# A change to a kernel

A Trainium2 kernel in raw Bass. Each change is traced through the code before it is run; then its result is given, and at the end why.

## The inputs

From the reference program:

~~~python
D_MODEL = 1024
BATCH = 1
SEQ = 256
DEPTH = 1
GRID_W = 64
CTX_LEN = 256
N_Q_HEADS = 8
N_KV_HEADS = 2
HEAD_DIM = 64
GROUP = N_Q_HEADS // N_KV_HEADS
ATTN_DIM = N_Q_HEADS * HEAD_DIM
KV_DIM = N_KV_HEADS * HEAD_DIM
CONV_DIM = D_MODEL - ATTN_DIM
MIX_DIM = ATTN_DIM + CONV_DIM
CONV_K = 3
OFF_K = ATTN_DIM
OFF_V = OFF_K + KV_DIM
OFF_B = OFF_V + KV_DIM
OFF_C = OFF_B + CONV_DIM
OFF_U = OFF_C + CONV_DIM
MIX_IN_DIM = OFF_U + CONV_DIM
D_FF = 2816
N_MOD = 9
ROPE_THETA = 10000.0
Q_BLOCK = 128
ATTN_SCALE = HEAD_DIM ** -0.5
EPS = 1e-6
A_GROUPS = 4
A_GROUP_DIM = 128
A_WIDTH = A_GROUPS * A_GROUP_DIM
CHUNK = 128
N_HEADS = 4
HEAD_DIM_2 = 128
B_WIDTH = N_HEADS * HEAD_DIM_2
KV_LATENT = 256
ROT_DIM = HEAD_DIM_2 // 4
IDX_HEADS = 4
IDX_DIM = 64
IDX_ROT = IDX_DIM // 4
TOPK_MAX = 256
ROPE_THETA_2 = 500000.0
N_BRANCHES = 2
PEER_HEADS = 8
PEER_KEY_DIM = 256
PEER_HALF = PEER_KEY_DIM // 2
N_KEYS = 128
N_EXPERTS = N_KEYS * N_KEYS
PEER_TOPK = 16
PEER_BLOCK = 128
def setup_inputs(seed=0):
    out = dict(first_inputs(seed))
    for name, value in second_inputs(seed + 1).items():
        if name != "x":
            out[name + "_2"] = value
    return out
def setup_inputs(seed=0):
    import zlib
    import numpy as np
    out = dict(_drawn_inputs(seed))
    spreads = {}
    factors = {'norm_ffn1': 3.909,
     'q_norm': 5.591,
     'k_norm': 5.942,
     'attn_out_norm': 3.184,
     'conv_out_norm': 3.26,
     'norm_ffn2': 3.898,
     'norm1_g_2': 2.845,
     'v_norm_g_2': 26.821,
     'v_norm_b_2': 25.757,
     'kv_norm_g_2': 8.0,
     'q_norm_g_2': 8.0,
     'k_norm_g_2': 8.0,
     'norm2_g_2': 37.784,
     'spatial_b_2': 3.754}
    for name, (base, spread) in spreads.items():
        noise = np.random.default_rng([zlib.crc32(name.encode()), seed]).standard_normal(out[name].shape)
        drawn = base * np.exp(spread * noise) if base else spread * noise
        out[name] = __import__('jax').numpy.asarray(drawn.astype(out[name].dtype))
    for name, factor in factors.items():
        out[name] = (out[name] * factor).astype(out[name].dtype)
    return out
~~~

## The kernel

This version passes the check below. Parts that the changes do not touch are left out, as marked.

~~~python
from contextlib import ExitStack
import numpy as np
import concourse.bass as bass
from concourse import mybir
F32 = mybir.dt.float32
U32 = mybir.dt.uint32
I32 = mybir.dt.int32
FR = mybir.dt.float32r
ALU = mybir.AluOpType
ACT = mybir.ActivationFunctionType
AX = mybir.AxisListType.X
EPS = 1e-6
BIG = 1e30
NS = 8
NSP = 4
AHEAD = 3
CV = {}
CVN = 0
for _n, _w in [("c2", 16), ("b_ada", 72), ("g_ffn1", 8), ("g_mix", 8), ("g_ffn2", 8), ("g_fin", 8),
               ("g_n1", 8), ("g_n2", 8), ("conv", 12), ("con", 4),
               ("kvn", 2), ("qn2", 1), ("kn2", 1)]:
    CV[_n] = (CVN, CVN + _w)
    CVN += _w
KC = {}
KCN = 0
for _n, _w in [("ident", 128), ("ones", 128), ("perm2", 128), ("perm3", 128), ("both", 128), ("perm4", 128),
               ("cosn", 128), ("sinn", 128), ("gqk", 256), ("cap", 512), ("iota", 16), ("inv2", 1), ("inv3", 1)]:
    KC[_n] = (KCN, KCN + _w)
# ... lines 29 to 35 left out
class Tally:
    def __init__(self, sem, step=1):
        self.sem, self.step, self.n, self.value, self.counted = sem, step, 0, {}, False
    def to(self, *name):
        self.n += 1
        self.value[name] = self.n * self.step
        return self.sem, self.step
    def also(self, *name):
        self.value[name] = self.n * self.step
    def at(self, *name):
        return self.sem, self.value[name] if self.counted else self.value.get(name, self.step)
# ... lines 47 to 51 left out
    def wait_ge(self, sem, value):
        if self.met.get(sem.name, 0) < value:
            self.met[sem.name] = value
            self.e.wait_ge(sem, value)
# ... lines 56 to 60 left out
class Banks:
    def __init__(self):
        self.of = {}
        self.restart()
    def restart(self):
        self.turn, self.held, self.use, self.i = list(range(6)), set(), {}, 0
    def order(self, turn):
        self.turn, self.i = list(turn), 0
    def take(self, key):
        while True:
            b = self.turn[self.i % len(self.turn)]
            self.i += 1
            if b not in self.held:
# ... lines 74 to 80 stand in the diff
GROUPS = (range(0, 3), range(3, 6), range(6, 8))
def outs(st_, rn):
    if (st_, rn) == ("f1", 1):
        return ([(d, 0, 512) for d in range(JOINT)] + [(d, 0, 256) for d in range(JOINT, 8)]
                + [(d, 256, 512) for d in range(JOINT, 8)])
    return [(d, 0, 512 if st_ == "f1" else 256) for d in range(8)]
def mix_order():
    out = [("proj", "q", c) for c in range(4)] + [("copy", "q"), ("proj", "kv", 0), ("rope", "q", 0), ("rope", "q", 1)]
# ... lines 89 to 158 left out
def peer_order(early, late):
# ... lines 160 to 169 left out
    def more():
        if work:
            out.append(work.pop(0))
            if out[-1][3] == 3:
                routed.add(out[-1][1:3])
# ... lines 175 to 180 left out
        times, before = use.get(n, (0, None))
        buf[t, k] = n, times + 1, before
        use[n] = times + 1, (t, k)
    for c in range(128):
        t, k0 = divmod(2 * c, 128)
        while (t, k0 // 16) not in routed:
            more()
        out.append(("gather", t, k0))
# ... lines 189 to 195 stand in the diff
    out.append(("finish", 1))
    return out, buf
def program(nc, T, out, dbg=None):
    ctx = ExitStack()
    with ctx:
# ... lines 201 to 204 left out
        mm, ac, dv, po = (Tally(sem(n)) for n in ("pe_group", "act_result", "dve_result", "pool_result"))
        s_hi, s_lo = sem("high_part"), sem("low_part")
        s_w = [sem(f"weights_in{i}") for i in range(NS)]
        s_a = [sem(f"ada_rows_in{i}") for i in range(3)]
        s_c, s_c2, s_c3, s_sb = (sem(n) for n in ("vectors_in", "gating_consts_in", "consts_in", "c_rows_in"))
        s_x = [sem("x_in0"), sem("x_in1")]
        s_uk, s_k, s_out, s_aon = sem("wuk_wuv_in"), sem("subkeys_in"), sem("out_stored"), sem("attn_out_gain_in")
        tallies = (mm, ac, dv, po)
        banks = Banks()
        psum = [ctx.enter_context(nc.psum_tensor(f"ps{i}", [128, 512], F32)) for i in range(8)]
        ring = sb("ring", [128, NS, 1024])
        with ExitStack() as once:
            WR, HR, AR = (once.enter_context(nc.sbuf_tensor(n, [128, w], FR))
                          for n, w in (("WR", 8192), ("HR", 8192), ("AR", 11264)))
        WF, HF, AA = (sb(n, [128, w]) for n, w in (("WF", 8192), ("HF", 8192), ("AF", 11264)))
        WS = WR[:, :].rearrange("p (s h c) -> p s h c", s=NSP, h=2)
        Hs = HR[:, :].rearrange("p (h k t) -> p h k t", h=2, k=8)
        XT = sb("XT", [128, 8, 512])
        AB = sb("AB", [128, 6144])
# ... lines 224 to 229 left out
        kc = sb("kc", [128, KCN])
        M = sb("M", [128, 72, 2])
# ... lines 232 to 239 left out
        def K(n):
            return kc[:, KC[n][0]:KC[n][1]]
        def Hp(k, a, b_):
            return Hs[:, 0, k, a:b_], Hs[:, 1, k, a:b_]
        def sq(a, b_):
            return sqf[:, 256 * a:256 * b_]
        def R(a, b_):
            return Rf[:, 256 * a:256 * b_]
        scv = sc2[:, :].rearrange("p (k s) -> p k s", k=8)
        sbc = AB[:, 0:2048].rearrange("p (s k) -> p s k", s=2)
        junk = AB[:, 2048:3072]
        BA = C("b_ada")
# ... lines 252 to 273 left out
        MXR = AR[:, 0:4096].rearrange("p (h k t) -> p h k t", h=2, k=8)
# ... lines 275 to 325 left out
        gate = AB[:, 4352:4608].rearrange("p (a b) -> p a b", a=2)
        av = AB[:, 4608:4864].rearrange("p (a b) -> p a b", a=2)
        D = AB[:, 4864:5888].rearrange("p (s c) -> p s c", s=8)
        at = [8192]
# ... lines 330 to 346 left out
        ijf = take(2, 16)
        oh = take(512)
        isel = take(2, 16)
# ... lines 350 to 358 stand in the diff
        def tile(src, nk, cols, *key):
            at_, parts = 0, []
            while at_ < nk:
                n = min(8, nk - at_)
                parts.append((len(W), at_, n))
                W.append((src[:, at_ * cols:(at_ + n) * cols], n, cols))
# ... lines 365 to 369 left out
                    tile(T[win][j], 8, 128, st_, "gate", j)
                    tile(T[win][22 + j], 8, 128, st_, "up", j)
# ... lines 372 to 375 left out
        ffn_tiles("f1", "f1i", "f1o", F1)
# ... lines 377 to 388 left out
        for s in SEC:
            if s[0] == "proj" and s[1] == "vA":
                tile(T["w2v"][s[2]], 2, 512, "vA", s[2])
            elif s[0] == "proj":
                src = T[s[1]][s[2]] if s[1] in ("wa", "wb") else T["w2"][base2[s[1]] + s[2]]
                tile(src, 8, 128, s[1], s[2])
        for d in range(8):
            tile(T["wo"][d], 8, 128, "wo", d)
        for s in PEER:
            if s[0] == "queries":
# ... lines 399 to 404 stand in the diff
        def halves(m):
            _, nk, cols = W[m]
            return [WS[:, m % NSP, h, 0:nk * cols].rearrange("p (k c) -> p k c", k=nk) for h in range(2)]
        def landed(r):
            return s_w[r % NS], 16 * (r // NS + 1)
        def emptied(key):
            t = ac if ("ps",) + key in ac.value else dv
# ... lines 412 to 420 stand in the diff
        def relu_of(i, p):
            return P2[:, p, :] if i else relu[:, p, :]
        def tensor_program(e):
            q = Once(e)
            banks.restart()
            def bank(*key):
                b, before = banks.take(key)
# ... lines 428 to 433 stand in the diff
                return e.matmul(o, l[1], r[0], start=False, stop=last)
            def project(key, rhs, N, ready):
                o = bank(*key)[:, 0:N]
                n = len(rhs)
                for m, k0, nk in TILES[key]:
                    q.wait_ge(s_lo, m + 1)
                    wh, wl = halves(m)
# ... lines 441 to 445 left out
                mm.also(*key)
            def total(key, N, lhs, part, summed, rest=None, rest_in=None):
                o = bank(*key)[:, 0:N]
                q.wait_ge(*summed)
                x = e.matmul(o, K(lhs), part, start=True, stop=rest is None)
                if rest is not None:
                    q.wait_ge(*rest_in)
# ... lines 453 to 472 stand in the diff
                    if st_ == "f2":
                        for ks in (range(0, 6), range(6, 8)):
                            for w in ("gate", "up"):
                                m = last_tile(st_, w, 0)
                                o = (bank(st_, w, 0) if ks[0] == 0 else bank_of(st_, w, 0))[:, 0:258]
                                q.wait_ge(s_lo, m + 1)
                                wh, wl = halves(m)
                                for k in ks:
                                    q.wait_ge(*dv.at("mo", "raw", k))
                                    x = three(o, (wh[:, k, :], wl[:, k, :]), (raw[0][:, k, :], raw[1][:, k, :]), k == 0, k == 7)
                                if ks[0]:
                                    x.then_inc(*mm.to("w", m))
                                    mm.also(st_, w, 0)
# ... lines 486 to 491 stand in the diff
                                project((st_, w, j), [(raw[0][:, k, :], raw[1][:, k, :]) for k in range(8)], 258,
                                        lambda k: dv.at("mo", "raw", k))
                    for d, a, z in outs(st_, rn):
                        project((st_, "out", rn, d, a), [(Ar[:, 0, k, a:z], Ar[:, 1, k, a:z]) for k in range(len(js))], z - a,
                                lambda k: dv.at(st_, "act", js[k]))
                        if (rn, d, a) == (1, JOINT, 256):
# ... lines 498 to 504 stand in the diff
                    nk, n = (2, 512) if w == "q" else (4, 256)
                    if c == 0:
                        for b in range(2):
                            bank(w, b)
                            banks.held.add(banks.of[w, b])
                    m = last_tile(w, c)
                    q.wait_ge(s_lo, m + 1)
                    wh, wl = halves(m)
# ... lines 513 to 576 left out
                elif s[0] == "out":
                    _, w, c = s
# ... lines 579 to 732 left out
            for ks in (range(0, 6), range(6, 8)):
                for d in range(2):
# ... lines 735 to 737 left out
                    wh, wl = halves(m)
# ... lines 739 to 748 left out
            for s in PEER:
# ... lines 750 to 761 left out
                elif s[0] == "route" and s[3] == 0:
                    _, t_, hd, _ = s
# ... lines 764 to 771 left out
                elif s[0] in ("turn_h", "turn_y"):
                    _, t_, h = s
                    o = bank(*s)
                    for k in range(4):
                        kk = 4 * h + k
                        q.wait_ge(*(ac.at("hf", kk) if s[0] == "turn_h" else dv.at("x2", kk)))
                        src = hF[:, kk, :] if s[0] == "turn_h" else xs[kk]
                        x = e.transpose(o[:, 128 * k:128 * k + 128], src[:, 128 * t_:128 * t_ + 128], K("ident"))
                    x.then_inc(*mm.to(*s))
                elif s[0] == "second":
                    _, t_, k0 = s
                    ab = 6 - 2 * t_
                    for k in (k0, k0 + 1):
                        n, times, _ = GB[t_, k]
                        if k == 0:
                            for b in (ab, ab + 1):
                                q.wait_ge(*emptied(banks.use[b]))
# ... lines 789 to 797 left out
        def scalar_program(e):
            q = Once(e)
            done = [0]
            def hi(upto):
                while done[0] < min(upto + 1, NW):
# ... lines 803 to 812 stand in the diff
                q.wait_ge(*mm.at(*key))
                e.copy(dst, src).then_inc(*ac.to("ps", *key))
                ac.also(*key)
# ... lines 816 to 818 left out
            def shifted(key, k, f, ns, sh):
                for s in range(ns):
                    a = slice(256 * s, 256 * s + 256)
                    q.wait_ge(*dv.at(key, "f", k, s))
                    e.activation(Hp(k, a.start, a.stop)[0], F[:, f, a], ACT.Identity, bias=sh[:, s:s + 1]).then_inc(
# ... lines 824 to 844 stand in the diff
                        hi_for(st_, "up", j)
                        if st_ == "f2":
                            q.wait_ge(*dv.at("shift", "gate", j))
                            e.activation(raw_gate(j), raw_gate(j), ACT.Silu, bias=raw_shift(j, 0)).then_inc(*ac.to("silu", j))
                            continue
                        q.wait_ge(*mm.at(st_, "gate", j))
                        if j >= 2:
                            q.wait_ge(*dv.at(st_, "act", j - 2))
                        e.activation(sg[:, j % 2, 0:N], bank_of(st_, "gate", j)[:, 0:N], ACT.Silu).then_inc(
# ... lines 854 to 858 left out
            def squares(key, k, src, ready, first, via):
# ... lines 860 to 864 left out
                e.activation(first if k == 0 else via[0](k), src, ACT.Square).then_inc(*ac.to("sq", key, k))
# ... lines 866 to 893 left out
            for s in MIX:
                if s[0] == "proj":
                    _, w, j = s
# ... lines 897 to 1079 left out
            for s in PEER:
# ... lines 1081 to 1087 left out
                elif s[0] == "route":
                    _, t_, hd, p = s
# ... lines 1090 to 1104 left out
                elif s[0] in ("turn_h", "turn_y"):
                    _, t_, h = s
                    if s[0] == "turn_y":
                        q.wait_ge(*mm.at("row", 0, NE - 1))
# ... lines 1109 to 1112 left out
                    else:
                        e.copy(yN[:, t_, 512 * h:512 * h + 512], bank_of(*s)[:, :]).then_inc(*ac.to("ps", *s))
                    ac.also(*s)
                elif s[0] == "second":
                    _, t_, k0 = s
                    for ks in alone(t_, k0):
                        w_ = av[:, t_, ks[0]:ks[-1] + 1]
                        q.wait_ge(*dv.at("dot", t_, ks[-1]))
                        e.activation(w_, w_, ACT.Gelu_apprx_tanh).then_inc(*ac.to("gelu", t_, ks[0]))
                        q.wait_ge(*dv.at("gate", t_, k0 // 16))
                        q.wait_ge(*ac.now())
                        for k in ks:
                            e.activation(av[:, t_, k:k + 1], av[:, t_, k:k + 1], ACT.Copy,
                                         scale=gate[:, t_, k:k + 1]).then_inc(*ac.to("weight", t_, k))
                        for k in ks:
                            if nd >= 8:
                                q.wait_ge(*mm.at("row", *divmod(nd - 8, 128)))
                            q.wait_ge(*ac.at("weight", t_, k))
                            e.activation(D[:, nd % 8, :], K("ident"), ACT.Copy, scale=av[:, t_, k:k + 1]).then_inc(
                                *ac.to("diag", t_, k))
# ... lines 1133 to 1146 stand in the diff
            def ada_row(i, src, n):
                for s in range(n):
                    o = src if s == n - 1 else junk
                    if o is junk and junked:
                        q.wait_ge(*junked[0])
                    e.tensor_tensor_reduce(o, src, sbc[:, s, :], 1.0, 0.0, ALU.mult, ALU.add,
                                           Mr[:, i, s:s + 1]).then_inc(*dv.to("ada row", i, s))
                    if o is junk:
                        junked[:] = [dv.now()]
            def ada_rows(n):
                for _ in range(n):
# ... lines 1158 to 1161 left out
                    which, j = divmod(i, 8)
# ... lines 1163 to 1165 left out
                    ada_row(i, AB[:, 3072 + 1024 * s_:4096 + 1024 * s_], n_)
                    dv.also("ada used", i)
                    if j == 7:
                        q.wait_ge(*dv.now())
                        e.tensor_tensor(M[:, 8 * which:8 * which + 8, 0:n_], Mr[:, 8 * which:8 * which + 8, 0:n_],
# ... lines 1171 to 1180 stand in the diff
                    q.wait_ge(*dv.now())
                    e.tensor_scalar(M[:, 8 * ch + j, :], Mr[:, 8 * ch + j, :], BA[:, 8 * ch + j:8 * ch + j + 1], None,
                                    ALU.add).then_inc(*dv.to("M", ch, j))
            def recip(key, r, N, inv, mul=None):
                q.wait_ge(*mm.at("rms", *key))
                src = bank_of("rms", *key)[:, 0:N]
                if mul is None:
                    e.tensor_scalar(r, src, inv, EPS, ALU.mult, ALU.add).then_inc(*dv.to("ps", "rms", *key))
                else:
                    q.wait_ge(*dv.now())
                    e.scalar_tensor_tensor(out=r, in0=src, scalar=inv, in1=mul, op0=ALU.mult, op1=ALU.mult).then_inc(
# ... lines 1192 to 1196 left out
            def last_square(key, src, dst, ready, scale=1.0):
                q.wait_ge(*ready)
                e.scalar_tensor_tensor(out=dst, in0=src, scalar=scale, in1=src, op0=ALU.mult, op1=ALU.mult).then_inc(
                    *dv.to("sqlast", key))
                if not isinstance(scale, float):
                    q.wait_ge(*dv.now())
                    e.tensor_scalar(dst, dst, scale, None, ALU.mult).then_inc(*dv.to("sqlast", key))
            def parts(dst, src, *name):
                e.tensor_copy(dst[0], src).then_inc(*dv.to(*name, "hi"))
                q.wait_ge(*dv.now())
                e.tensor_tensor(dst[1], src, dst[0].bitcast(F32), ALU.subtract).then_inc(*dv.to(*name))
            def low_shifted(key, k, f, ns, sh):
                for s in range(ns):
                    a = slice(256 * s, 256 * s + 256)
                    hi, low = Hp(k, a.start, a.stop)
                    q.wait_ge(*ac.at(key, "hi", k, s))
                    e.scalar_tensor_tensor(out=low, in0=F[:, f, a], scalar=sh[:, s:s + 1], in1=hi.bitcast(F32),
                                           op0=ALU.add, op1=ALU.subtract).then_inc(*dv.to(key, "h", k, s))
                dv.also(key, "h", k)
            def modulated(key, gain, ish, ns, r, free_f):
                while ("M", ish + 1) not in dv.value or ada[0] < 8 * ish + 16:
                    ada_rows(1)
                sh, scl = M[:, 8 * ish:8 * ish + 8, :], M[:, 8 * ish + 8:8 * ish + 16, :]
                q.wait_ge(*dv.at("M", ish + 1))
                e.scalar_tensor_tensor(out=co[:, :, 0:ns], in0=scl[:, :, 0:ns], scalar=1.0,
# ... lines 1222 to 1243 stand in the diff
                                       op1=ALU.mult).then_inc(*dv.to("f1", "co", j))
# ... lines 1245 to 1260 stand in the diff
                    Ar = AR[:, :].rearrange("p (h k t) -> p h k t", h=2, k=len(js))
                    for i, j in enumerate(js):
                        lo_for(st_, "gate", j)
                        if rows:
                            ada_rows(1 + (i % 2 == 0))
                        lo_for(st_, "up", j)
                        g_ = sg[:, j % 2, 0:N]
                        if st_ == "f2":
                            g_, u_ = raw_gate(j), raw_up(j)
                            og, ou = bank_of(st_, "gate", j), bank_of(st_, "up", j)
                            q.wait_ge(*mm.at(st_, "gate", j))
                            e.tensor_tensor(g_, og[:, 0:256], R(2, 3), ALU.mult).then_inc(*dv.to("gate", j))
                            e.tensor_copy(raw_shift(j, 0), og[:, 256:257]).then_inc(*dv.to("ps", st_, "gate", j))
                            dv.also("shift", "gate", j)
                            q.wait_ge(*mm.at(st_, "up", j))
                            e.tensor_tensor(u_, ou[:, 0:256], R(2, 3), ALU.mult).then_inc(*dv.to("up", j))
                            e.tensor_copy(raw_shift(j, 1), ou[:, 256:257]).then_inc(*dv.to("ps", st_, "up", j))
                            q.wait_ge(*dv.now())
                            q.wait_ge(*ac.at("silu", j))
# ... lines 1280 to 1286 left out
                        e.tensor_tensor(g_, g_, bank_of(st_, "up", j)[:, 0:N], ALU.mult).then_inc(
                            *dv.to("ps", st_, "up", j))
# ... lines 1289 to 1321 left out
                e.tensor_scalar(r, bank_of("rms", "f1", t_)[:, 0:256], 1.0 / 1024, EPS, ALU.mult, ALU.add).then_inc(
                    *dv.to("ps", "rms", "f1", t_))
# ... lines 1324 to 1332 left out
            def mix_low(t_, k):
                a = slice(256 * t_, 256 * t_ + 256)
                hi, low = Hp(k, a.start, a.stop)
# ... lines 1336 to 1370 left out
                e.tensor_tensor(tmp, src, sin, ALU.mult).then_inc(*dv.to("ps", "rope", *key))
# ... lines 1372 to 1594 left out
            e.tensor_scalar(ra, bank_of("rms", "f2")[:, 0:256], 1.0 / 1024, EPS, ALU.mult, ALU.add).then_inc(
                *dv.to("ps", "rms", "f2"))
# ... lines 1597 to 1600 left out
            e.scalar_tensor_tensor(out=rc, in0=bank_of("rms", "f2g")[:, 0:256], scalar=1.0 / 1024, in1=rc, op0=ALU.mult,
                                   op1=ALU.add).then_inc(*dv.to("ps", "rms", "f2g"))
# ... lines 1603 to 1696 left out
                    e.tensor_tensor(ki, o[:, 0:256], rt[:, 3, :], ALU.mult).then_inc(*dv.to("ps", "rope", w, j))
# ... lines 1698 to 1738 left out
                    e.tensor_scalar(rq, bank_of("rms", "q2")[:, 0:8], 128 * EPS, None, ALU.add).then_inc(
                        *dv.to("ps", "rms", "q2"))
# ... lines 1741 to 1882 left out
                    e.tensor_scalar(gg, gg, small[:, c + 2:c + 3], None, ALU.mult).then_inc(*dv.to("gate", t_, hd))
            for s in PEER:
# ... lines 1885 to 1891 left out
                elif s[0] == "dot":
                    _, t_, k0 = s
                    q.wait_ge(*ac.at("turn_h", t_, 1))
                    for k in (k0, k0 + 1):
                        n, times, _ = GB[t_, k]
# ... lines 1897 to 1909 left out
        def pool_program(e):
            q = Once(e)
            def add_squares(key, n, dst, via):
                for k in range(1, n):
                    q.wait_ge(*ac.at("sq", key, k))
# ... lines 1915 to 1924 stand in the diff
            add_squares("f1", JOINT, sq(0, 2), lambda k: sq(2, 4))
            for t_, key in enumerate(("f1x", "f1c")):
                for k in range(JOINT, 7):
                    q.wait_ge(*ac.at("sq", key, k))
# ... lines 1929 to 1935 stand in the diff
                                gqk[:, g, :].unsqueeze(1).broadcast_to([128, 2, 64]), ALU.mult).then_inc(*po.to("tables"))
            e.memset(pad, 0.0).then_inc(*po.to("pad"))
            add_squares("c", 3, sq(0, 1), lambda k: sq(1, 2))
# ... lines 1939 to 1943 left out
                    e.tensor_tensor(sq(o, o + 1), sq(o, o + 1), sq(2 + o, 3 + o), ALU.add).then_inc(*po.to("sq", key, k))
            q.wait_ge(*mm.at("f2", "out", 0, 7, 0))
            e.dma_start(wuk.rearrange("p k c -> p (k c)"), T["wuk"][0]).then_inc(s_uk, 16)
            e.dma_start(wuv.rearrange("p k c -> p (k c)"), T["wuv"][0]).then_inc(s_uk, 16)
# ... lines 1948 to 1967 left out
            for c in range(3):
                q.wait_ge(*ac.at("mg hi", c))
                e.tensor_tensor(mgp[:, 1, 2 * c:2 * c + 2, :], F[:, c, :].rearrange("p (j t) -> p j t", j=2),
                                mgp[:, 0, 2 * c:2 * c + 2, :].bitcast(F32), ALU.subtract).then_inc(*po.to("mg", c))
            add_squares("wo", 7, sq(0, 1), lambda k: sq(1 + (k - 1) % 3, 2 + (k - 1) % 3))
            for s in PEER:
                if s[0] != "gather":
                    continue
                _, t_, k0 = s
                q.wait_ge(*dv.at("idx", t_, k0 // 16))
                for k in (k0, k0 + 1):
                    n, times, before = GB[t_, k]
# ... lines 1980 to 1987 stand in the diff
                    e.indirect_dma_start(gbuf[n], None, T["puv"], bass.IndirectOffsetOnAxis(
# ... lines 1989 to 2014 stand in the diff
                    for i, n in enumerate(("vg", "vb", "bs")):
                        e.dma_start(bc[:, i, :], T[n].partition_broadcast(128)).then_inc(s_c2, 16)
                    e.dma_start(aon, T["aon"].partition_broadcast(128)).then_inc(s_aon, 16)
                    e.dma_start(wsp, T["wsp"]).then_inc(s_c2, 16)
                    e.dma_start(posi, T["pos"].partition_broadcast(128)).then_inc(s_c2, 16)
# ... lines 2020 to 2027 stand in the diff
            for t_ in range(2):
                for h in range(2):
# ... lines 2030 to 2040 left out
        def _(e):
            tensor_program(e)
        @block.vector
        def _(e):
            vector_program(e)
        @block.scalar
        def _(e):
            scalar_program(e)
        @block.gpsimd
        def _(e):
            pool_program(e)
        @block.sync
        def _(e):
# ... lines 2054 to 2108 left out
    mi, w2 = i["w_mix_in"][0], i["w_in_2"][0]
# ... lines 2110 to 2113 left out
    kcst = constants()
# ... lines 2115 to 2134 left out
        "w_ada": tiles(i["w_ada"][0][:, :2048]),
        "w_adaT": i["w_ada"][0].T.reshape(72, 128, 1024), "c": i["c"][0], "cctx": i["c_ctx"], "f1i": tiles(i["w_ffn1_in"][0]), "f1o": tiles(i["w_ffn1_out"][0]),
# ... lines 2137 to 2139 left out
        "w2": tiles(w2r), "w2v": wide(w2[:, 512:1024], 512),
        "wuk": tiles(i["w_uk_2"][0]), "wuv": tiles(i["w_uv_2"][0]),
        "wa": pairs(i["w_a_out_2"][0]), "wb": pairs(i["w_b_out_2"][0]), "wo": tiles(i["w_o_2"][0]),
        "wq": tiles(i["peer_wq_2"][0]),
# ... lines 2144 to 2152 left out
    arrays, T = {}, {}
# ... lines 2154 to 2156 left out
        T[name] = nc.dram_tensor(f"in_{name}", a.shape, mybir.dt.from_np(a.dtype), kind="ExternalInput").ap()
# ... lines 2158 to 2162 left out
~~~

## The check

Each version is built for the chip and then run in the instruction-level simulator with its race detector on. The run must end, and the outputs must be finite and agree with the reference within bounds. A version can fail by a data race, a semaphore race, a deadlock, NaN or inf, wrong values, a read of memory that it has not written, or a refusal by the build. The simulator fills memory that was never written with NaN and refuses most reads of bytes that still belong to an earlier tile. The race detector takes semaphore waits and drains, with what follows from them, as order. Queue order serves between TensorE's matmuls and transposes, except in the row-tile case below; on another engine it does not order a compute instruction's write after an earlier compute instruction's read, whatever the distance. It also counts as data races, when nothing orders them, two engines on one PSUM bank and 32-partition quadrant, reads included; two matmuls from different row tiles of one tiling mode into one bank and quadrant; and two Pool instructions in which different Q7 cores both read or both write the same 16 partitions, the cores being counted from each operand's start partition. A wait on an engine's compute instruction covers its earlier compute instructions. Most reads of SBUF or PSUM bytes last written under another tensor's name are refused, padding included.

## Change 1, to the kernel above

~~~diff
--- before.py
+++ after.py
@@ -74,7 +74,17 @@
                 break
         before, self.use[b], self.of[key] = self.use.get(b), key, b
         return b, before
-ADA = [("pe", 0), ("dve", 5), ("pe", 1), ("dve", 6), ("dve", 7), ("pe", 2), ("pe", 3), ("pe", 4)]
+ADA = ("pe", "pe", "pe", "pe", "pe", "dve", "dve", "dve")
+LOADS = []
+for _n in (5, 0, 6, 1, 2, "w0", "w1", 7, 3, "w2", "w3", 4):
+    LOADS += [("w", int(_n[1]))] if isinstance(_n, str) else [("ada", _n, 0), ("ada", _n, 1)]
+COLS = (5, 6, 0, 1, 2, 7, 3, 4)
+EARLY_LO = 2
+OPEN = [("rows", i) for i in range(4)] + [("ada", 0), ("ada", 1), ("column", 0), ("rms",), ("ada", 2), ("column", 1), ("ada", 3),
+                                          ("column", 2)]
+OPEN += [("f1", j, (0, 1)) for j in COLS[:3]] + [("f1", j, (2,)) for j in COLS[:3]] + [("ada", 4)]
+OPEN += [("f1", j, (3,)) for j in COLS[:3]] + [("column", 3)] + [("f1", j, range(4)) for j in COLS[3:5]] + [("column", 4)]
+OPEN += [("f1", j, range(4)) for j in COLS[5:]]
 JOINT = 3
 BMID = {3: ("qi", 1), 6: ("ki", 0)}
 UNSCALED = ("qi", "ki", "ck")
@@ -189,7 +199,8 @@
         out.append(("dot", t, k0))
         if c == 40:
             out.extend([("turn_y", i // 2, i % 2) for i in range(4)])
-        more()
+        if c % 8 < 5:
+            more()
         out.append(("second", t, k0))
         if c == 67:
             out.append(("finish", 0))
@@ -350,9 +361,7 @@
         gbuf = [AA[:, 6144:8192], AA[:, 4096:6144], HF[:, 4096:6144], HF[:, 6144:8192], work[:, 0:2048], work[:, 2048:4096]]
         gbuf += [AA[:, 2048:4096]]
         NE = len(gbuf)
-        gbuf += [ring[:, i:i + 2, :].rearrange("p s c -> p (s c)") for i in range(0, NS, 2)]
-        gbuf += [r_[:, 2048 * i:2048 * i + 2048] for r_, n in ((WF, 4), (HF, 2)) for i in range(n)]
-        NB = len(gbuf)
+        NB = NE + NS // 2 + NSP + 2
         s_g = [sem(f"row_in{i}") for i in range(NB)]
         PEER, GB = peer_order(NE, NB - NE)
         W, TILES = [], {}
@@ -399,6 +408,17 @@
                 for j in (2 * s[1], 2 * s[1] + 1):
                     tile(T["wq"][j], 8, 128, "wq", j)
         NW = len(W)
+        late = []
+        for i in range(0, NS, 2):
+            m = max(m for m in range(NW) if (2 * len(ADA) + m) % NS in (i, i + 1))
+            assert m > 3
+            late.append((m - AHEAD, s_lo, m, ring[:, i:i + 2, :].rearrange("p s c -> p (s c)")))
+        for i in range(NSP):
+            m = max(m for m in range(NW) if m % NSP == i)
+            late.append((m, mm, m, WF[:, 2048 * i:2048 * i + 2048]))
+        late += [(NW, mm, NW - 1, HF[:, 2048 * i:2048 * i + 2048]) for i in range(2)]
+        late.sort(key=lambda x: x[0])
+        gbuf += [x[3] for x in late]
         NA = 2 * len(ADA)
         def last_tile(*key):
             return TILES[key][-1][0]
@@ -412,9 +432,15 @@
             return t.at("ps", *key)
         def bank_of(*key):
             return psum[banks.of.get(key, 0)]
-        def ada_used(r):
-            who, j = ADA[r // 2]
-            return (mm if who == "pe" else dv).at("ada", j, r % 2)
+        def ring_of(m):
+            return LOADS.index(("w", m)) if m < 4 else NA + m
+        def start_used(r):
+            if LOADS[r][0] == "w":
+                return s_lo, LOADS[r][1] + 1
+            _, j, which = LOADS[r]
+            return (mm if ADA[j] == "pe" else dv).at("ada", j, which)
+        crow = AA[0:1, 0:2048]
+        arow = AA[0:2, 2048:2048 + 8 * 256].rearrange("p (j c) -> p j c", j=8)
         items = [(n // 8, n % 8) for n in range(16)]
         items2 = [(hd, i) for i in range(2) for hd in range(4)]
         KEYS = (128, 256)
@@ -428,6 +454,9 @@
                 if before:
                     q.wait_ge(*emptied(before))
                 return psum[b]
+            def bank_index(*key):
+                bank(*key)
+                return banks.of[key]
             def three(o, l, r, first, last):
                 e.matmul(o, l[0], r[0], start=first, stop=False)
                 e.matmul(o, l[0], r[1], start=False, stop=False)
@@ -453,20 +482,46 @@
                     x = e.matmul(o, K(lhs), rest, start=False, stop=True)
                 x.then_inc(*mm.to(*key))
             q.wait_ge(s_c, 32)
-            q.wait_ge(*ac.at("silu c"))
-            for who, j in ADA[0::1]:
-                if who != "pe":
-                    if j == 7:
-                        total(("rms", "x"), 512, "ones", sq(0, 2), po.at("sq", "x", 6), sq(2, 4), dv.at("sqlast", "x"))
-                    continue
-                o = bank("ada", j)
-                for which in range(2):
-                    r = 2 * ADA.index(("pe", j)) + which
-                    q.wait_ge(*landed(r))
-                    w = ring[:, r % NS, :].rearrange("p (k c) -> p k c", k=8)
-                    for k in range(8):
-                        x = e.matmul(o[:, 2 * which:2 * which + 2], w[:, k, :], scv[:, k, :], start=k == 0, stop=k == 7)
-                    x.then_inc(*mm.to("ada", j, which))
+            for s in OPEN:
+                if s[0] == "rows":
+                    o = bank(*s)
+                    q.wait_ge(s_sb, 32)
+                    e.matmul(o[:, :], K("ones")[0:1, :], crow[:, 512 * s[1]:512 * s[1] + 512], start=True, stop=True).then_inc(
+                        *mm.to(*s))
+                elif s[0] == "ada":
+                    j = s[1]
+                    o = bank("ada", j)
+                    q.wait_ge(*ac.at("silu c"))
+                    for which in range(2):
+                        r = LOADS.index(("ada", j, which))
+                        q.wait_ge(*landed(r))
+                        w = ring[:, r % NS, :].rearrange("p (k c) -> p k c", k=8)
+                        for k in range(8):
+                            x = e.matmul(o[0:2, 128 * which:128 * which + 128], scv[:, k, :], w[:, k, :], start=k == 0, stop=k == 7)
+                        x.then_inc(*mm.to("ada", j, which))
+                elif s[0] == "column":
+                    o = bank("column", s[1])
+                    q.wait_ge(*ac.at("ps", "ada", s[1]))
+                    for which in range(2):
+                        x = e.transpose(o[:, 2 * which:2 * which + 2], arow[:, s[1], 128 * which:128 * which + 128],
+                                        K("ident")[0:2, 0:2])
+                    x.then_inc(*mm.to("column", s[1]))
+                elif s[0] == "rms":
+                    total(("rms", "x"), 512, "ones", sq(0, 2), po.at("sq", "x", 6), sq(2, 4), dv.at("sqlast", "x"))
+                else:
+                    _, k, ms = s
+                    for m in ms:
+                        w_ = ("gate", "up")[m % 2]
+                        if k == COLS[0]:
+                            banks.held.add(bank_index("f1", w_, m // 2))
+                        q.wait_ge(s_lo, m + 1)
+                        wh, wl = halves(m)
+                        q.wait_ge(*dv.at("f1", "h", k))
+                        x = three(bank_of("f1", w_, m // 2)[:, :], (wh[:, k, :], wl[:, k, :]), Hp(k, 0, 512), k == COLS[0], k == COLS[7])
+                        if k == COLS[7]:
+                            x.then_inc(*mm.to("w", m))
+                            mm.also("f1", w_, m // 2)
+            banks.held.clear()
             def ffn(st_, N, rounds):
                 for rn, js in enumerate(rounds):
                     Ar = AR[:, :].rearrange("p (h k t) -> p h k t", h=2, k=len(js))
@@ -486,6 +541,8 @@
                         total(("rms", "mo"), 256, "ones", sq(0, 1), po.at("sq", "mo", 6), sq(1, 2), dv.at("sqlast", "mo"))
                     for j in js:
                         for w in ("gate", "up"):
+                            if st_ == "f1" and j < 2:
+                                continue
                             if st_ == "f1":
                                 project((st_, w, j), [Hp(k, 0, N) for k in range(8)], N, lambda k: dv.at(st_, "h", k))
                             elif j:
@@ -498,7 +555,7 @@
                             total(("rms", st_, 0), 256, "ones", sq(0, 1), po.at("sq", "f1x", 6), sq(2, 3), dv.at("sqlast", "f1x"))
             ffn("f1", 512, F1)
             banks.order(range(8))
-            q.wait_ge(s_c3, 32)
+            q.wait_ge(s_c3, 16)
             for s in MIX:
                 if s[0] == "proj" and s[1] in ("q", "kv"):
                     _, w, c = s
@@ -803,10 +860,10 @@
                     m = done[0]
                     done[0] += 1
                     _, nk, cols = W[m]
-                    q.wait_ge(*landed(NA + m))
+                    q.wait_ge(*landed(ring_of(m)))
                     if m >= NSP:
                         q.wait_ge(*mm.at("w", m - NSP))
-                    e.copy(WS[:, m % NSP, 0, 0:nk * cols], ring[:, (NA + m) % NS, 0:nk * cols]).then_inc(s_hi, 1)
+                    e.copy(WS[:, m % NSP, 0, 0:nk * cols], ring[:, ring_of(m) % NS, 0:nk * cols]).then_inc(s_hi, 1)
             def hi_for(*key):
                 hi(last_tile(*key) + AHEAD)
             def evac(dst, key, src):
@@ -824,21 +881,43 @@
                         *ac.to(key, "hi", k, s))
             q.wait_ge(s_c, 32)
             e.activation(sc2[:, :], C("c2"), ACT.Silu).then_inc(*ac.to("silu c"))
-            q.wait_ge(s_sb, 32)
-            e.activation(AB[:, 0:2048], AB[:, 0:2048], ACT.Silu).then_inc(*ac.to("silu rows"))
-            for k in range(7):
+            def silu_rows(i):
+                q.wait_ge(*mm.at("rows", i))
+                e.activation(AB[:, 512 * i:512 * i + 512], bank_of("rows", i)[:, :], ACT.Silu).then_inc(*ac.to("ps", "rows", i))
+            def square_x(k):
                 q.wait_ge(s_x[k // 4], 16)
                 if k > 3:
                     q.wait_ge(*po.at("sq", "x", k - 3))
                 e.activation(sq(0, 2) if k == 0 else F[:, k % 3, :], XT[:, k, :], ACT.Square).then_inc(*ac.to("sq", "x", k))
+            def row_out(j):
+                q.wait_ge(*mm.at("ada", j, 1))
+                e.copy(arow[:, j, :], bank_of("ada", j)[0:2, 0:256]).then_inc(*ac.to("ps", "ada", j))
+            def column(n):
+                shifted("f1", COLS[n], n % 3, 2, M[:, COLS[n], :])
+            silu_rows(0)
+            silu_rows(1)
+            square_x(0)
+            silu_rows(2)
+            square_x(1)
+            silu_rows(3)
+            for k in range(2, 7):
+                square_x(k)
+            row_out(0)
+            row_out(1)
+            hi(1)
+            row_out(2)
             root(("x",), R(0, 2))
-            order = (5, 6, 7, 0, 1, 2, 3, 4)
-            for n in range(9):
-                if n == 7:
-                    hi(AHEAD - 1)
-                if n:
-                    j = order[n - 1]
-                    shifted("f1", j, (n - 1) % 3, 2, M[:, j, :])
+            column(0)
+            column(1)
+            row_out(3)
+            hi(2)
+            column(2)
+            hi(3)
+            column(3)
+            column(4)
+            row_out(4)
+            for n in range(5, 8):
+                column(n)
             def ffn(st_, N, rounds, squares):
                 for rn, js in enumerate(rounds):
                     for j in js:
@@ -1133,14 +1212,16 @@
                             nd += 1
         def vector_program(e):
             q = Once(e)
-            done, ada, junked = [0], [16], []
+            done, ada, junked = [EARLY_LO], [16], []
             def lo(upto):
                 while done[0] < min(upto + 1, NW):
                     m = done[0]
                     done[0] += 1
                     _, nk, cols = W[m]
+                    if m == EARLY_LO:
+                        q.wait_ge(s_lo, EARLY_LO)
                     q.wait_ge(s_hi, m + 1)
-                    e.tensor_tensor(WS[:, m % NSP, 1, 0:nk * cols], ring[:, (NA + m) % NS, 0:nk * cols],
+                    e.tensor_tensor(WS[:, m % NSP, 1, 0:nk * cols], ring[:, ring_of(m) % NS, 0:nk * cols],
                                     WS[:, m % NSP, 0, 0:nk * cols].bitcast(F32), ALU.subtract).then_inc(s_lo, 1)
             def lo_for(*key):
                 lo(last_tile(*key) + AHEAD)
@@ -1171,10 +1252,9 @@
                                         BA[:, 8 * which:8 * which + 8].unsqueeze(2).broadcast_to([128, 8, n_]),
                                         ALU.add).then_inc(*dv.to("M", which))
             def ada_pair(j):
-                p = ADA.index(("dve", j))
-                q.wait_ge(*ac.at("silu rows"))
+                q.wait_ge(*ac.at("ps", "rows", 3))
                 for which, ch in enumerate((1, 0)):
-                    r = 2 * p + which
+                    r = LOADS.index(("ada", j, which))
                     q.wait_ge(*landed(r))
                     ada_row(8 * ch + j, ring[:, r % NS, :], 2)
                     dv.also("ada", j, which)
@@ -1222,22 +1302,27 @@
                                        in1=C(gain).unsqueeze(2).broadcast_to([128, 8, ns]), op0=ALU.add,
                                        op1=ALU.mult).then_inc(*dv.to(key, "co"))
             q.wait_ge(s_c, 32)
+            last_square("x", XT[:, 7, :], sq(2, 4), (s_x[1], 16))
             ada_pair(5)
-            last_square("x", XT[:, 7, :], sq(2, 4), (s_x[1], 16))
             ada_pair(6)
-            ada_pair(7)
+            def made(j):
+                q.wait_ge(*mm.at("column", j))
+                for which, ch in enumerate((1, 0)):
+                    x = e.tensor_scalar(M[:, 8 * ch + j, :], bank_of("column", j)[:, 2 * which:2 * which + 2],
+                                        BA[:, 8 * ch + j:8 * ch + j + 1], None, ALU.add)
+                    x.then_inc(*dv.to("M", ch, j))
+                dv.also("ps", "column", j)
+            made(0)
             recip(("x",), R(0, 2), 512, 1.0 / 1024)
-            order = (5, 6, 7, 0, 1, 2, 3, 4)
-            for n, j in enumerate(order):
-                if n == 7:
-                    lo(AHEAD - 1)
-                if j < 5:
-                    q.wait_ge(*mm.at("ada", j, 1))
-                    for which, ch in enumerate((1, 0)):
-                        x = e.tensor_scalar(M[:, 8 * ch + j, :], bank_of("ada", j)[:, 2 * which:2 * which + 2],
-                                            BA[:, 8 * ch + j:8 * ch + j + 1], None, ALU.add)
-                        x.then_inc(*dv.to("M", ch, j))
-                    dv.also("ps", "ada", j)
+            for n, j in enumerate(COLS):
+                if n == 1:
+                    made(1)
+                if n == 3:
+                    lo(2)
+                    ada_pair(7)
+                    lo(3)
+                if n in (4, 6, 7):
+                    made({4: 2, 6: 3, 7: 4}[n])
                 q.wait_ge(*dv.at("M", 0, j))
                 e.scalar_tensor_tensor(out=co[:, j, :], in0=M[:, 8 + j, :], scalar=1.0,
                                        in1=C("g_ffn1")[:, j:j + 1].broadcast_to([128, 2]), op0=ALU.add,
@@ -1245,16 +1330,15 @@
                 q.wait_ge(*dv.now())
                 q.wait_ge(*ac.at("root", "x"))
                 if n >= 3:
-                    q.wait_ge(*dv.at("f1", "h", order[n - 3]))
+                    q.wait_ge(*dv.at("f1", "h", COLS[n - 3]))
                 for s in range(2):
                     a = slice(256 * s, 256 * s + 256)
                     e.scalar_tensor_tensor(out=F[:, n % 3, a], in0=XT[:, j, a], scalar=co[:, j, s:s + 1],
                                            in1=R(0, 2)[:, a], op0=ALU.mult, op1=ALU.mult).then_inc(
                                                *dv.to("f1", "f", j, s))
                 if n:
-                    jj = order[n - 1]
-                    low_shifted("f1", jj, (n - 1) % 3, 2, M[:, jj, :])
-            low_shifted("f1", 4, 7 % 3, 2, M[:, 4, :])
+                    low_shifted("f1", COLS[n - 1], (n - 1) % 3, 2, M[:, COLS[n - 1], :])
+            low_shifted("f1", COLS[7], 7 % 3, 2, M[:, COLS[7], :])
             def ffn(st_, N, rounds, im, rows, after):
                 ns = N // 256
                 for rn, js in enumerate(rounds):
@@ -1915,10 +1999,13 @@
                     q.wait_ge(*po.now())
                     e.tensor_tensor(dst, dst, via(k), ALU.add).then_inc(*po.to("sq", key, k))
             add_squares("x", 7, sq(0, 2), lambda k: F[:, k % 3, :])
+            for m in range(EARLY_LO):
+                q.wait_ge(s_hi, m + 1)
+                e.tensor_tensor(WS[:, m, 1, :], ring[:, ring_of(m) % NS, :], WS[:, m, 0, :].bitcast(F32), ALU.subtract).then_inc(s_lo, 1)
             for i in range(16, 72):
                 s_ = (i - 16) % 3
                 if i < 19:
-                    q.wait_ge(s_c, 32)
+                    q.wait_ge(*dv.at("ada", 7, 1))
                 else:
                     q.wait_ge(*dv.at("ada used", i - 3))
                 e.dma_start(AB[:, 3072 + 1024 * s_:4096 + 1024 * s_], T["w_adaT"][i]).then_inc(s_a[s_], 16)
@@ -1929,7 +2016,7 @@
                     q.wait_ge(*po.now())
                     e.tensor_tensor(sq(t_, t_ + 1), sq(t_, t_ + 1), sq(2 + t_, 3 + t_), ALU.add).then_inc(*po.to("sq", key, k))
             q.wait_ge(*mm.at("f1", "out", 1, 7, 256))
-            q.wait_ge(s_c3, 32)
+            q.wait_ge(s_c3, 16)
             q.wait_ge(*dv.at("M", 8))
             for dst, table, g in ((cq, "cosn", 0), (sq_, "sinn", 1), (ck_, "cosn", 2), (sk_, "sinn", 3)):
                 e.tensor_tensor(dst, K(table).rearrange("p (i d) -> p i d", i=2),
@@ -1980,8 +2067,11 @@
                     if before:
                         q.wait_ge(*mm.at("row", *before))
                     elif n >= NE:
-                        q.wait_ge(s_lo, NW)
-                        q.wait_ge(*mm.at("wq", 15))
+                        _, by, m, _ = late[n - NE]
+                        if by is mm:
+                            q.wait_ge(*mm.at("w", m))
+                        else:
+                            q.wait_ge(s_lo, m + 1)
                     else:
                         q.wait_ge(*dv.at("peer", "h", 7))
                         q.wait_ge(*mm.at("turn_h", 1, 1))
@@ -1989,26 +2079,26 @@
                         ap=idx[:, t_, k:k + 1], axis=0)).then_inc(s_g[n], 16)
         def sync_program(e):
             q = Once(e)
+            for i, n in enumerate(("c", "cctx")):
+                e.dma_start(crow[:, 1024 * i:1024 * i + 1024], T[n].partition_broadcast(1)).then_inc(s_sb, 16)
+            e.dma_start(kc[:, 0:KC["ones"][1]], T["kcst"][:, 0:KC["ones"][1]]).then_inc(s_c, 16)
             e.dma_start(cv[:, :], T["cvec"]).then_inc(s_c, 16)
-            e.dma_start(K("ones"), T["kcst"][:, KC["ones"][0]:KC["ones"][1]]).then_inc(s_c, 16)
-            for i, n in enumerate(("c", "cctx")):
-                e.dma_start(sbc[:, i, :], T[n].partition_broadcast(128)).then_inc(s_sb, 16)
-            for p, (who, j) in enumerate(ADA):
-                if p == 2:
-                    for k in range(0, 8, 4):
-                        e.dma_start(XT[:, k:k + 4, :], T["xT"][:, k:k + 4, :]).then_inc(s_x[k // 4], 16)
-                for which, ch in enumerate((1, 0)):
-                    r = 2 * p + which
-                    if r >= NS:
-                        q.wait_ge(*ada_used(r - NS))
-                    e.dma_start(ring[:, r % NS, :], T["w_ada"][8 * ch + j] if who == "pe" else T["w_adaT"][8 * ch + j]).then_inc(
-                        s_w[r % NS], 16)
+            for k in range(0, 8, 4):
+                e.dma_start(XT[:, k:k + 4, :], T["xT"][:, k:k + 4, :]).then_inc(s_x[k // 4], 16)
+            for r, load in enumerate(LOADS):
+                if r >= NS:
+                    q.wait_ge(*start_used(r - NS))
+                if load[0] == "w":
+                    src = W[load[1]][0]
+                else:
+                    _, j, which = load
+                    src = T["w_ada" if ADA[j] == "pe" else "w_adaT"][8 * (1 - which) + j]
+                e.dma_start(ring[:, r % NS, :], src).then_inc(s_w[r % NS], 16)
             first_mo, first_wq = TILES["gb", 0][0][0], TILES["wq", 0][0][0]
-            for m in range(NW):
+            for m in range(4, NW):
                 src, nk, cols = W[m]
                 r = NA + m
-                if m == 1:
-                    e.dma_start(kc[:, 0:KC["ones"][0]], T["kcst"][:, 0:KC["ones"][0]]).then_inc(s_c3, 16)
+                if m == 6:
                     e.dma_start(kc[:, KC["ones"][1]:KCN], T["kcst"][:, KC["ones"][1]:KCN]).then_inc(s_c3, 16)
                 if m == first_mo:
                     q.wait_ge(*dv.at("M", 8))
@@ -2020,8 +2110,8 @@
                 if m == first_wq + 1:
                     q.wait_ge(*dv.at("merged", 3))
                     e.dma_start(skw, T["sk"]).then_inc(s_k, 16)
-                if r - NS < NA:
-                    q.wait_ge(*ada_used(r - NS))
+                if r - NS < len(LOADS):
+                    q.wait_ge(*start_used(r - NS))
                 else:
                     q.wait_ge(s_lo, m - NS + 1)
                 e.dma_start(ring[:, r % NS, 0:nk * cols], src).then_inc(s_w[r % NS], 16)
~~~

### Trace

1. Hunks in diff order.
- `ADA` becomes a table of engines by column. `LOADS`, `COLS`, `EARLY_LO` and `OPEN` are new.
- `peer_order` calls `more()` on five trips in eight.
- The late gather buffers come from a sorted `late` list (ring pairs, WF slots, HF halves).
- New helpers: `ring_of`, `start_used`, `crow`, `arow`.
- PE follows `OPEN`: broadcast rows, ada as [2,128] rows, transposed columns, and f1 tiles 0-3 accumulated column by column. `ffn` skips j<2.
- The `s_c3` waits drop to 16.
- ACT and DVE openings are reordered. Pool makes the low parts of m=0,1.
- Pool gathers wait per buffer. Sync follows `LOADS`.

2. Ring indices. `LOADS` places 5 at r=0,1; 0 at 2,3; 6 at 4,5; 1 at 6,7; 2 at 8,9; w0,w1 at 10,11; 7 at 12,13; 3 at 14,15; w2,w3 at 16,17; 4 at 18,19. That is 20 entries, and NA+4 = 20, so m=4 continues at slot 4. `landed(10)` is s_w[2] at 32, and `landed(20)` is s_w[4] at 48. Reuse: r=8 waits for ada 5; r=10 for PE ada 0; r=12 for ada 6; r=16 for ada 2; r=18 for s_lo 1; r=20 for ada 7; r=24 for s_lo 3; r=28 (m=12) for s_lo 5, which frees m=4 in slot 4. All match.

3. Does the source half match? The load takes `8 * (1 - which) + j`, so which=0 is ch 1, and both `ada_pair` and `made` enumerate (1, 0). The new matmul has stationary scv [128,2] and moving w [128,128], giving c.T@w in [2,128]. `row_out` copies 256 columns. The transpose of [2,128] against ident[0:2,0:2] gives [128,2], so `M` receives the former values. The second group's start clears bits in the same bank but leaves the first group's data, as the Trainium skill's PSUM page states. The first group is already finished.

4. Broadcast rows. `crow` is AA[0:1,0:2048], filled by two DMAs (s_sb 32). `ones` and `ident` are both in kc[:,0:256], which with cv gives s_c 32. The K=1 fp32 matmul fills 512 columns, one bank. ACT Silu writes four 512-column pieces of AB, which is `sbc`'s (s k) order. DVE waits for rows 3, which covers the earlier pieces. `crow` and `arow` are written and read through AA. Later AR writes follow matmuls on f1 tiles that come after every column transpose, so that reuse is ordered.

5. PSUM banks, turn 0..5. Rows take 0-3, ada 0 and 1 take 4 and 5, column 0 takes 0, rms 1, ada 2 takes 2, column 1 takes 3, ada 3 takes 4, column 2 takes 5. Tile m=0 takes 0 (after column 0 is emptied) and m=1 takes 1 (after rms). m=2 takes 2 (after ACT's copy of ada 2), ada 4 takes 3, m=3 takes 4, column 3 takes 5. Column 4 skips held 0,1,2 and takes 3 after row_out(4). Each `bank` waits for the previous user's "ps" increment; `made` gives `dv.also("ps","column",j)` after both reads. No accumulator is overwritten while held. Gate 2 then takes bank 4 and waits for up 1 to be emptied.

6. Can the opening lock up? ACT needs ada 0, ada 1, w0, w1 and ada 2 before root x. PE reaches ada 2 after rms, which needs only squares, and r=8..11 need only ada 5 and ada 0. DVE needs column 0 before `recip`; PE issues it before rms.
At n=3 DVE needs s_hi 3 and 4. ACT's hi(2) follows row_out(3), whose matmul precedes all f1 tiles; hi(3) follows column(2), whose F was written at n=2. For r=16,17 ada 2 is enough.
`made(2)` at n=4 needs column 2, before the f1 tiles. `made(3)` at n=6 needs h of 5, 6 and 0 (the last written at n=3), s_lo 4, and column 2 emptied at n=4. `made(4)` at n=7 needs h of columns 1 and 2 (written by n=5) and row_out(4), which follows ACT column(4). No cycle.

7. f1 accumulation. COLS begins with 5 and ends with 4; start is k==5 and stop k==4 for m=0..3. OPEN gives m 0,1 columns 5,6,0, then m=2, then m=3, then columns 1,2 and 7,3,4 for all four. Each tile gets all eight columns once. `("w", m)` is counted at the last one. Tiles 0..3 are gate/up 0 and gate/up 1, exactly what `ffn` skips. ACT's hi(4) waits for w 0, which needs only `low_shifted(COLS[7])`, ahead of DVE's `ffn`.

8. s_lo has two producers. Pool increments to 1 and 2, and DVE waits `q.wait_ge(s_lo, EARLY_LO)` before its first increment. Thus 1 and 2 can come only from Pool, and 3 onward only from DVE. Both Pool subtractions start at partition 0 over 128 partitions, so each Q7 core keeps its own partitions, and their operands are SBUF. They write different slots.

9. F reuse. DVE's first F write follows root x, then rms, then `po.at("sq","x",6)`, so Pool has finished its F reads. Later slots wait for h of n-3, itself after ACT's hi read. F's allocation is left out; the verdict does not assume an overlap.

10. Constants. s_c3 now gets only one DMA of 16, at m==6; both printed waiters use 16. Any further waiter stands in left-out lines.

11. Gather buffers. NB is NE+4+4+2, as before. A ring pair waits for s_lo m+1 with m the last tile in either slot: DVE has read it, and ACT before it through s_hi. A WF slot of 2048 columns is one WS slot; `mm.at("w", m)` for its last tile covers PE's final read. Both HF halves wait for w NW-1. Names stay `ring`, WF, HF, so no alias read arises.

12. Does slower `more()` leave work out? `while (t, k0 // 16) not in routed` still forces parts 0 to 3 of every route before its gather, up to (1,7), and five calls of `more()` in every eight of the 128 trips make 80, against 70 pieces of work left. Can a gather on a late buffer wait for a wq tile that PE issues after that gather's `second`? The rule choosing n in `peer_order` is left out, so no finding rests on it. The individual waits are no later than the former wait for all of wq; the hidden choice of n is the remaining exposure.

13. Weighing. No printed fault was met. The riskiest new access is the shared low-part production on s_lo and WS, closed by `q.wait_ge(s_lo, EARLY_LO)`. Next is early reuse of ring and WF, closed by the last-tile waits. The residual risk is a deadlock from the hidden buffer choice or a hidden s_c3 wait. The forecast is a pass.

Verdict before the run: it passes the check (chance of passing: 76 in 100).

### Result

The version passed the check.

## Why change 1 passed

A near version deadlocked:

~~~text
DeadlockException: Deadlock detected!
simulate(): machine quiescent with 18 timeline(s) still parked — deadlock:
  core 0 I-11291: parked on SemWait { wait: SyncWait { sync_type: semaphore, id: 102, ant_name: Some("dve_result"), wait_mode: sem_ge_imm, wait_value: Some(280), wait_reg: None }, receive_overhead_ns: 8 }
  core 0 I-13723: parked on SemWait { wait: SyncWait { sync_type: semaphore, id: 119, ant_name: Some("consts_in"), wait_mode: sem_ge_imm, wait_value: Some(32), wait_reg: None }, receive_overhead_ns: 8 }
[cut]
~~~

From that version to this one:

~~~diff
--- before.py
+++ after.py
@@ -556,5 +556,5 @@
             ffn("f1", 512, F1)
             banks.order(range(8))
-            q.wait_ge(s_c3, 32)
+            q.wait_ge(s_c3, 16)
             for s in MIX:
                 if s[0] == "proj" and s[1] in ("q", "kv"):
@@ -2017,5 +2017,5 @@
                     e.tensor_tensor(sq(t_, t_ + 1), sq(t_, t_ + 1), sq(2 + t_, 3 + t_), ALU.add).then_inc(*po.to("sq", key, k))
             q.wait_ge(*mm.at("f1", "out", 1, 7, 256))
-            q.wait_ge(s_c3, 32)
+            q.wait_ge(s_c3, 16)
             q.wait_ge(*dv.at("M", 8))
             for dst, table, g in ((cq, "cosn", 0), (sq_, "sinn", 1), (ck_, "cosn", 2), (sk_, "sinn", 3)):
~~~

The place where the near version broke is the count on `s_c3`. Before the change two DMAs fed it: one for `kc[:, 0:KC["ones"][0]]` and one for `kc[:, KC["ones"][1]:KCN]`, 32 in all. The change moves the first range, with `ones`, into one early load on `s_c`, so only the DMA under `if m == 6:` still increments `s_c3`, by 16. A wait can then ask for no more than 16. Both printed waits say `q.wait_ge(s_c3, 16)`: the one after `ffn("f1", 512, F1)` in the tensor program and the one ahead of the table products in the Pool program. `s_c` keeps 32, from the merged constants load and `cvec`.

The near version differs only in those two lines, which still said 32. Its message shows an instruction parked on `consts_in` with `wait_value: Some(32)`, a value that nothing can bring about. The wait on `dve_result` at 280 is likely a consequence, since the other engines need work that lies behind the parked one; the message does not say which engine holds which id. The rule, that a semaphore must receive increments reaching each awaited value, comes from the code's counts and the message.

On a chip. No chip run of this version is shown, and a pass in the simulator leaves that open.

The trace in hindsight. Step 10 decided it: one DMA of 16 is left and both printed waits ask for 16. Steps 2 and 8 close the other new counts, the ring reuse and the two producers of `s_lo`.

Step 5 holds on recount where it says "Gate 2 then takes bank 4": column 3 has bank 5 and column 4 bank 3, so the next take is 4, whose last user is up 1. 

Steps 9, 10 and 12 leaned on left-out lines: F's allocation, further `s_c3` waiters and the choice of n in `peer_order`. The pass settles the last two for the simulator's run, and finds no fault from the first.

To carry over. When a change merges or drops a DMA that increments a semaphore, recount the increments left and compare the total with every wait on that semaphore, on every engine.
